# A change to a kernel

A Trainium2 kernel in raw Bass for eight cores. Each change is traced through the code before it is run; then its result is given, and at the end why.

## The inputs

From the reference program:

~~~python
D_MODEL = 1024
BATCH = 8
SEQ = 8192
DEPTH = 1
DEC_BATCH = 16
DEC_SEQ = 4096
PAST_LEN = 128
GRID_W = 64
N_MEM = 256
F_GROUPS = 4
F_GROUP_DIM = 96
F_WIDTH = F_GROUPS * F_GROUP_DIM
NA_HEADS = 6
NA_HEAD_DIM = 64
NA_WIDTH = NA_HEADS * NA_HEAD_DIM
CA_HEADS = 4
CA_HEAD_DIM = 64
CA_WIDTH = CA_HEADS * CA_HEAD_DIM
NA_KH_MAX = 8
NA_KW = 16
NA_QBLK = 16
NA_KBLK = 32
N_BRANCH = 3
IN_SPLITS = (F_WIDTH, F_WIDTH, 3 * NA_WIDTH, NA_WIDTH, CA_WIDTH, CA_WIDTH, N_BRANCH * D_MODEL)
IN_WIDTH = F_WIDTH * 2 + NA_WIDTH * 4 + CA_WIDTH * 2 + N_BRANCH * D_MODEL
EPS = 1e-6
NEG = -1e30
kernel_name = "hybrid_fnet_natten_memory_encoder"
def setup_inputs(seed: int = 0) -> dict:
    key = jax.random.key(seed)
    ks = jax.random.split(key, 16)
    f32 = jnp.float32
    nrm = lambda k, shape, s: jax.random.normal(k, shape, f32) * s
    return {
        "x_prompt": nrm(ks[0], (BATCH, SEQ, D_MODEL), 1.0),
        "x_sample": nrm(ks[1], (DEC_BATCH, DEC_SEQ, D_MODEL), 1.0),
        "mem_prompt": nrm(ks[2], (BATCH, N_MEM, D_MODEL), 1.0),
        "mem_sample": nrm(ks[3], (DEC_BATCH, N_MEM, D_MODEL), 1.0),
        "g_norm": 1.0 + nrm(ks[4], (DEPTH, D_MODEL), 0.02),
        "w_in": nrm(ks[5], (DEPTH, D_MODEL, IN_WIDTH), D_MODEL ** -0.5),
        "na_rpb": nrm(ks[6], (DEPTH, NA_HEADS, 2 * NA_KH_MAX - 1, 2 * NA_KW - 1), 0.1),
        "g_mem": 1.0 + nrm(ks[7], (DEPTH, D_MODEL), 0.02),
        "w_mem_kv": nrm(ks[8], (DEPTH, D_MODEL, 2 * CA_WIDTH), D_MODEL ** -0.5),
        "w_f_out": nrm(ks[9], (DEPTH, F_WIDTH, D_MODEL), F_WIDTH ** -0.5),
        "w_na_out": nrm(ks[10], (DEPTH, NA_WIDTH, D_MODEL), NA_WIDTH ** -0.5),
        "w_ca_out": nrm(ks[11], (DEPTH, CA_WIDTH, D_MODEL), CA_WIDTH ** -0.5),
        "w_out": nrm(ks[12], (DEPTH, D_MODEL, D_MODEL), D_MODEL ** -0.5),
        "g_final": 1.0 + nrm(ks[13], (D_MODEL,), 0.02),
    }
~~~

## The kernel

This version passes the check below. Parts that the changes do not touch are left out, as marked.

~~~python
import numpy as np
from contextlib import ExitStack
import concourse.bass as bass
import concourse.mybir as mybir
from concourse.bass_utils import run_bass_kernel_spmd
F32 = mybir.dt.float32
BF16 = mybir.dt.bfloat16
AF = mybir.ActivationFunctionType
ALU = mybir.AluOpType
D = 1024
EPS = 1e-6
NCORES = 8
# ... lines 13 to 18 stand in the diff
    def __len__(self):
        return len(self.a)
    def push(self, x):
# ... lines 22 to 50 left out
class Pool:
    def __init__(self, name, aps, psum=False, fifo=False):
        self.name = name
        self.aps = aps
        self.psum = psum
        self.fifo = fifo
        self.free = [(0.0, i) for i in range(len(aps))]
        self.prev = [[] for _ in aps]
        self.waiting = []
        self.nseq = 0
        self.nextseq = 0
class Tile:
    __slots__ = ('pool', 'buf', 'seq', 'w', 'r', 'users', 'left', 'fin', 'free_t', 'prev', 'ap', 'sem')
    def __init__(self, pool=None, ap=None, sem=None):
        self.pool = pool
        self.ap = ap
        self.buf = None
        self.w = []
        self.r = []
        self.users = []
        self.left = 0
        self.fin = 0.0
        self.free_t = 0.0
        self.prev = []
        self.sem = sem
        self.seq = 0
        if pool is not None:
            self.seq = pool.nseq
            pool.nseq += 1
    @property
    def a(self):
        return self.ap if self.pool is None else self.pool.aps[self.buf]
class Unit:
    __slots__ = ('eng', 'fns', 'deps', 'cost', 'sem', 'hint', 'tiles', 'writes', 'nbytes', 'users', 'ndep', 'ready', 'fin', 'done', 'dl')
class Trk:
    ENG = ['pe', 'act', 'dve', 'pool', 'sp']
    DMA_RATE = 300e3
    DMA_LAT = 2.2
    def __init__(self, nc, es):
        self.nc = nc
        self.es = es
        self.psem = {e: es.enter_context(nc.semaphore('prog_' + e)) for e in ['pe', 'act', 'dve', 'pool']}
        self.dsem = {}
        self.units = []
        self.hint = 0.0
    def hop(self, a, b):
        if a.sem is not None:
# ... lines 98 to 101 left out
    def op(self, eng, fns, cost, reads=(), writes=(), adds=(), alloc=(), after=(), dma=None, nbytes=0, hint=None):
        u = Unit()
        uid = len(self.units)
        deps = set(after)
        for t in reads:
            deps.update(t.w)
            if t.pool is not None and t.pool.psum:
                deps.update(t.r)
        for t in writes:
            deps.update(t.w)
            deps.update(t.r)
        deps.discard(uid)
        tiles = []
        for t in list(reads) + list(writes) + list(adds) + list(alloc):
            if t not in tiles:
                tiles.append(t)
        for t in reads:
            t.r.append(uid)
        for t in writes:
            t.w = [uid]
            t.r = []
        for t in adds:
            t.w.append(uid)
        for t in tiles:
            t.users.append(uid)
        u.eng = eng
        u.fns = fns if isinstance(fns, list) else [fns]
        u.deps = deps
        u.cost = cost
        u.sem = dma
        u.nbytes = nbytes
        u.hint = self.hint if hint is None else hint
        u.tiles = tiles
        u.writes = list(writes) + list(adds)
        u.users = []
        u.fin = None
        u.done = False
        self.units.append(u)
        return uid
    def dma(self, eng, out, in_, nbytes, sem, reads=(), writes=(), adds=(), after=(), hint=None):
        fn = lambda e, out=out, in_=in_: e.dma_start(out=out(), in_=in_())
# ... lines 143 to 148 stand in the diff
        t.buf = buf
# ... lines 150 to 156 stand in the diff
        E = self.ENG
        for i, u in enumerate(U):
            u.ndep = len(u.deps)
# ... lines 160 to 163 left out
        for i in range(n - 1, -1, -1):
# ... lines 165 to 170 left out
            if u.sem is not None:
# ... lines 172 to 182 left out
        left = n
        busy = {e: 0.0 for e in E}
        while left:
# ... lines 186 to 205 left out
            late = 0.0
            blocked = None
            need = [t for t in u.tiles if t.pool is not None and t.buf is None]
            picks = []
            for t in need:
                p = t.pool
                if (p.fifo and t.seq != p.nextseq + len([x for x in picks if x[0].pool is p])) or len(p.free) <= len([x for x in picks if x[0].pool is p]):
                    blocked = p
                    break
                skip = [x[1] for x in picks if x[0].pool is p]
                f = min(x for x in p.free if x not in skip)
                picks.append((t, f))
                if t in u.writes and f[0] > late:
                    late = f[0]
            if blocked is not None:
                blocked.waiting.append(i)
                continue
# ... lines 223 to 226 left out
                pe_.push((late, d, i))
                continue
            woken = []
            for t, f in picks:
                p = t.pool
                p.free.remove(f)
                t.buf = f[1]
                t.free_t = f[0]
                t.prev = p.prev[f[1]]
                if p.fifo:
                    p.nextseq += 1
                    woken.append(p)
            if u.sem is not None:
                dma_free = max(dma_free, st) + u.nbytes / self.DMA_RATE
                fin = dma_free + self.DMA_LAT
                free_at[e] = st + (0.7 if e == 'pool' else 0.08)
            else:
                fin = st + u.cost
# ... lines 245 to 278 left out
    def emit(self):
# ... lines 280 to 283 left out
        for u in U:
            if u.sem is not None:
                name, t = u.sem
                u.sem = name if t is None else '%s_%d' % (name, t.buf)
                if u.sem not in self.dsem:
                    self.dsem[u.sem] = self.es.enter_context(nc.semaphore('d_' + u.sem))
# ... lines 290 to 292 left out
        for e in self.ENG:
            for i in order[e]:
                u = U[i]
                if u.sem is not None:
                    dcnt[u.sem] += 16
                    tok[i] = (u.sem, dcnt[u.sem])
# ... lines 299 to 302 left out
        for e in self.ENG:
            L = lists[e]
            wd = {}
            for i in order[e]:
# ... lines 307 to 317 left out
                for k, v in need.items():
# ... lines 319 to 321 left out
                    sem = self.psem[k] if k in self.psem else self.dsem[k]
                    L.append(lambda en, sem=sem, v=v: en.wait_ge(sem, v))
                for fn in u.fns[:-1]:
                    L.append(fn)
                if u.sem is not None:
                    sem = self.dsem[u.sem]
                    L.append(lambda en, fn=u.fns[-1], sem=sem: fn(en).then_inc(sem, 16))
                else:
                    sem = self.psem[e]
                    L.append(lambda en, fn=u.fns[-1], sem=sem: fn(en).then_inc(sem, 1))
            for k, v in list(cnt.items()) + list(dcnt.items()):
                if v > 0 and wd.get(k, 0) < v:
                    wd[k] = v
                    sem = self.psem[k] if k in self.psem else self.dsem[k]
                    L.append(lambda en, sem=sem, v=v: en.wait_ge(sem, v))
# ... lines 337 to 357 left out
def c_act(n):
    return 0.172 + n / 1200.0
def c_dve(n, per=1.0):
    return 0.155 + n / (960.0 * per)
def c_mm(n):
    return max(n, 62) / 2400.0 + 0.0025
KINDS = {
# ... lines 365 to 367 left out
def _consts():
# ... lines 369 to 373 left out
    for kind, L, nb in (('p', 128, 1), ('s', 64, 2)):
        H = L // 2 + 1
        N = 64 * L
# ... lines 377 to 384 left out
        c['f1_' + kind] = f.astype(np.float32)
        cc = np.arange(64)[:, None, None]
        k = np.arange(H)[None, :, None] + L * np.arange(64)[None, None, :]
        th = 2 * np.pi * ((cc * k) % N) / N
# ... lines 389 to 397 stand in the diff
        out.append((i // 49) * 96 + i % 49)
    for i in range(188):
        out.append((i // 47) * 96 + 96 - (1 + i % 47))
    return np.array(out)
def _build_etabs(rpb):
    kc = np.arange(64)[:, None]
    qc = np.arange(64)[None, :]
# ... lines 405 to 419 left out
def build_nc():
    nc = bass.Bass("TRN2", target_bir_lowering=False)
    dt_in = lambda name, shape: nc.dram_tensor(name, list(shape), F32, kind="ExternalInput").ap()
    xp = dt_in("xp", [8192, D])
    xs = dt_in("xs", [2, 4096, D])
    mem = dt_in("mem", [3, 256, D])
    gn = dt_in("gn", [128, 8])
    gmm = dt_in("gmm", [128, 8])
    gfin = dt_in("gfin", [128, D])
    w_in = dt_in("w_in", [D, 5888])
# ... lines 430 to 433 left out
    w_o = dt_in("w_o", [D, D])
    cst = {k: dt_in("c_" + k, v.shape) for k, v in _consts().items()}
# ... lines 436 to 439 left out
    kmd = nc.dram_tensor("kmd", [3, 128, 512], BF16).ap()
    vmd = nc.dram_tensor("vmd", [3, 128, 520], BF16).ap()
    with ExitStack() as es:
# ... lines 443 to 451 stand in the diff
        banks += [es.enter_context(nc.psum_tensor("ps%d" % i, [128, 512], F32))[:] for i in range(4)]
# ... lines 453 to 466 stand in the diff
            o = sm[0]
            sm[0] += (nbytes + 31) // 32 * 32
            return static(name, o, shape, dt)
        ident = small('ident', 256, [128, 128], BF16)
        gn_t = small('gn_t', 32, [128, 8], F32)
        gmm_t = small('gmm_t', 32, [128, 8], F32)
        sgn = small('sgn', 4, [128, 1], F32)
        mh = small('mh', 4, [128, 1], F32)
        SS = Pool('ss', [small('ss%d' % i, 4, [128, 1], F32).ap for i in range(4)])
        RD = Pool('rden', [small('rd%d' % i, 24, [128, 6], F32).ap for i in range(4)])
        o_KM = sm[0]
        f1 = {k: static('f1_' + k, o_KM + 256 * i, [128, 128], BF16) for i, k in enumerate(('p', 's'))}
        o = o_Y
        Wf1 = static('Wf1', o, [128, 8, 384], BF16); o += 6144
        cs96 = static('cs96', o, [96, 98], BF16); o += 224
# ... lines 482 to 487 left out
        def copy_op(eng, out, in_, n, reads, writes=(), adds=(), per=1.0, hint=None, scale=None):
# ... lines 489 to 496 left out
            return 'act' if cp_ctr[0] % 2 else 'dve'
        def load_cast(dst, dst_ap, src, rows, w, eng, scale=None, scale_tile=None, hint=None):
            s = Tile(X1)
# ... lines 500 to 511 stand in the diff
            T.op('pe', [lambda e, k=k: e.transpose(out=bv()[:, k, :], in_=xn.a[:, k * 128:(k + 1) * 128], identity=ident.a) for k in range(8)],
                 8 * c_mm(128), reads=[xn, ident], writes=[b], alloc=[hT])
            dst = (lambda: hT.a) if dst_ap is None else dst_ap
            if eng == 'act':
                T.op('act', lambda e: e.activation(out=dst(), in_=bv(), func=AF.Copy), c_act(1024), reads=[b], adds=[hT])
            else:
                T.op('dve', lambda e: e.tensor_copy(out=dst(), in_=bv()), c_dve(1024, 2.0), reads=[b], adds=[hT])
        def transpose_dma(dst, dst_ap, src, src_ap, nbytes, sem):
            T.op('sp', lambda e: e.dma_start_transpose(out=dst_ap(), in_=src_ap()), 0.0, reads=[src], writes=[dst], dma=(sem, dst), nbytes=2 * nbytes)
# ... lines 521 to 528 stand in the diff
            b = bank()
            wt = Tile(WFT)
            bv = lambda b=b: b.a.bitcast(BF16).rearrange("p (k t) -> p k t", k=8)
            T.op('pe', [lambda e, k=k, g=g, bv=bv: e.transpose(out=bv()[0:96, g, :], in_=Wf1.a[:, k, g * 96:(g + 1) * 96], identity=ident.a) for g in range(4)],
                 4 * c_mm(128), reads=[Wf1, ident], writes=[b], alloc=[wt])
            copy_op(alt(), lambda wt=wt: wt.a, lambda bv=bv: bv()[0:96, 0:4, :], 512, [b], writes=[wt])
            b2 = bank()
            T.op('pe', [lambda e, g=g, wt=wt, b2=b2: e.matmul(b2.a[:, g * 98:(g + 1) * 98], lhsT=wt.a[:, g, :], rhs=cs96.a, start=True, stop=True) for g in range(4)],
                 4 * c_mm(98), reads=[wt, cs96], writes=[b2])
            copy_op(alt(), lambda k=k: Wp.a[:, k, :].rearrange("p (ri g j) -> p g ri j", ri=2, g=4), lambda b2=b2: b2.a[:, 0:392].rearrange("p (g ri j) -> p g ri j", g=4, ri=2), 392, [b2], adds=[Wp])
# ... lines 539 to 552 stand in the diff
            T.hint = hint
# ... lines 554 to 563 stand in the diff
            for hp in range(2):
                b = bank()
                T.op('pe', [lambda e, k=k, hp=hp, b=b: e.matmul(b.a[:, 0:256], lhsT=Wkv.a[:, k, hp * 128:(hp + 1) * 128], rhs=mt.a[:, k, :], start=(k == 0), stop=(k == 7)) for k in range(8)],
                     8 * c_mm(256), reads=[mt, Wkv], writes=[b], alloc=[kt])
# ... lines 568 to 574 left out
            T.dma('sp', lambda: kmd[mi], lambda: kt.a.rearrange("p a b -> p (a b)"), 131072, ('kmd%d' % mi, None), reads=[kt], writes=[kmdt[mi]])
            T.dma('sp', lambda: vmd[mi], lambda: vt.a.rearrange("p a b c -> p (a b c)"), 133120, ('vmd%d' % mi, None), reads=[vt], writes=[vmdt[mi]])
        kmdt = [Tile() for _ in range(3)]
# ... lines 578 to 594 stand in the diff
                if half == 0:
                    pp = Tile(PAIR)
# ... lines 597 to 609 stand in the diff
            L, H = KINDS[kind]['L'], KINDS[kind]['H']
            nb = 128 // L
            S = 64 * L
            col0 = 0 if kind == 'p' else 8192
            Gs = []
            T.hint = base
            for q in range(2):
                G = Tile(G_pool[q])
                Gs.append(G)
                for c0 in range(0, 98, 4):
                    nch = min(4, 98 - c0)
# ... lines 621 to 624 left out
            for q in range(2):
                G = Gs[q]
                Y = Tile(Y_pool)
                for bb in range(nb):
                    for k0 in range(0, H, 4):
# ... lines 630 to 643 left out
                        if a1 > a0:
                            stop = L - a1
                            copy_op(alt(), lambda yv=yv, a0=a0, stop=stop: yv()[:, ::-1, ::-1, L - a0:stop:-1], lambda b=b, nk=nk, a0=a0, a1=a1, k0=k0: b.a[0:98, 0:nk * 128].rearrange("p (k d q) -> p d q k", k=nk, d=2)[:, :, :, a0 - k0:a1 - k0], (a1 - a0) * 128, [b], adds=[Y])
                T.dma('sp', lambda q=q: yT[q * 98:(q + 1) * 98, col0:col0 + 8192], lambda Y=Y: Y.a[0:98, 0, :], 98 * 16384, ('yTd', None), reads=[Y], adds=[ydt[kind]])
                for gi in range(2):
# ... lines 649 to 655 stand in the diff
        for mi in range(3):
            memory(mi, 130.0 + 12 * mi)
        early = [Wf1, cs96, Wkv]
        pools0 = {}
        def uids_of(*names):
            out = []
            for i, u in enumerate(T.units):
                for t in u.tiles:
                    if (t.pool is not None and t.pool.name in names) or (t.pool is None and t.sem in names):
                        out.append(i)
                        break
# ... lines 667 to 762 stand in the diff
            T.dma('sp', lambda: km.a.rearrange("p a b -> p (a b)"), lambda: kmd[mi], 131072, ('KmT', None), reads=[kmdt[mi]], writes=[km])
            T.dma('sp', lambda: vm.a.rearrange("p a b c -> p (a b c)"), lambda: vmd[mi], 133120, ('Vm', None), reads=[vmdt[mi]], writes=[vm])
            yk = ydt['p'] if mi == 0 else ydt['s']
# ... lines 766 to 784 stand in the diff
                T.op('dve', lambda e: e.scalar_tensor_tensor(out=th.a[:, 0:n], in0=th.a[:, 0:n], scalar=1.0, in1=b.a[:, 0:n], op0=ALU.add, op1=ALU.mult), c_dve(n), reads=[b, th], writes=[th])
            def attend_out(bo, nh, th, dst):
                n = nh * 64
# ... lines 788 to 792 left out
                T.op('dve', lambda e: e.tensor_tensor(out=hd(ab), in0=ov()[:, :, 0:64], in1=hd(th), op=ALU.mult), c_dve(n), reads=[bo, th], writes=[ab])
                transpose_dma(dst, lambda: dst.a, ab, lambda: ab.a[:, 0:n], n * 256, dst.pool.name)
            def tile(t):
# ... lines 796 to 802 stand in the diff
                elif t < 2:
                    taus = [0, 1, 2, 3]
                else:
                    taus = [nt - 4, nt - 3, nt - 2, nt - 1]
                Ps = []
                for tau in taus:
                    small_ = len(taus) == 5 and tau == t + 2
                    kt = K[tau]
# ... lines 811 to 833 left out
                bo = bank()
                nk = len(taus)
                T.op('pe', [lambda e, hh=hh, i=i, tau=tau: e.matmul(bo.a[:, hh * 65:(hh + 1) * 65], lhsT=Ps[i].a[:, (hh % 2) * 3 + hh // 2, :], rhs=V[tau].a[:, hh, :], start=(i == 0), stop=(i == nk - 1)) for hh in range(6) for i, tau in enumerate(taus)],
# ... lines 837 to 849 stand in the diff
                fns = []
                for hp in range(2):
# ... lines 852 to 856 left out
                for par in range(2):
                    bb = (b0, b1)[par]
                    T.op('act', lambda e, bb=bb, par=par: e.activation(out=pc.a[:, par * 512:(par + 1) * 512], in_=bb.a, func=AF.Exp, scale=0.125), c_act(512), reads=[bb], adds=[pc])
                bo2 = bank()
                T.op('pe', [lambda e, hh=hh, ck=ck: e.matmul(bo2.a[:, hh * 65:(hh + 1) * 65], lhsT=pc.a[:, ((hh % 2) * 4 + (hh // 2) * 2 + ck) * 128:((hh % 2) * 4 + (hh // 2) * 2 + ck + 1) * 128], rhs=vm.a[:, ck, hh, :], start=(ck == 0), stop=(ck == 1)) for hh in range(4) for ck in range(2)],
# ... lines 862 to 868 stand in the diff
                yb = Tile(YB)
# ... lines 870 to 889 stand in the diff
                             nkc * c_mm(512), reads=[act_, W_], writes=[by], after=[ug])
                        T.op('dve', lambda e, t2=t2, by=by: e.scalar_tensor_tensor(out=t2.a, in0=t2.a, scalar=1.0, in1=by.a, op0=ALU.add, op1=ALU.mult), c_dve(512), reads=[t2, by], writes=[t2])
                        if bi == 0:
# ... lines 893 to 899 left out
                for half in range(2):
                    ob = bank()
                    T.op('pe', [lambda e, k=k, half=half, ob=ob: e.matmul(ob.a, lhsT=mt.a[:, k * 128:(k + 1) * 128], rhs=Wo.a[:, k, half * 512:(half + 1) * 512], start=(k == 0), stop=(k == 7)) for k in range(8)],
                         8 * c_mm(512), reads=[mt, Wo], writes=[ob])
# ... lines 904 to 911 stand in the diff
                    front(t)
                if t >= 3:
                    T.hint = t_B + (g0 + t - 2) * T0
# ... lines 915 to 941 left out
    shared.update(_build_etabs(np.asarray(na_rpb, dtype=np.float32)[0]))
# ... lines 943 to 953 left out
~~~

## The check

Each version is built for the chip and then run in the instruction-level simulator with its race detector on. The run must end, and the outputs must be finite and agree with the reference within bounds. A version can fail by a data race, a semaphore race, a deadlock, NaN or inf, wrong values, a read of memory that it has not written, or a refusal by the build. The simulator fills memory that was never written with NaN and refuses most reads of bytes that still belong to an earlier tile. The race detector takes semaphore waits and drains, with what follows from them, as order. Queue order serves between TensorE's matmuls and transposes, except in the row-tile case below; on another engine it does not order a compute instruction's write after an earlier compute instruction's read, whatever the distance. It also counts as data races, when nothing orders them, two engines on one PSUM bank and 32-partition quadrant, reads included; two matmuls from different row tiles of one tiling mode into one bank and quadrant; and two Pool instructions in which different Q7 cores both read or both write the same 16 partitions, the cores being counted from each operand's start partition. A wait on an engine's compute instruction covers its earlier compute instructions. Most reads of SBUF or PSUM bytes last written under another tensor's name are refused, padding included.

## Change 1, to the kernel above

~~~diff
--- before.py
+++ after.py
@@ -13,6 +13,7 @@
 GM_OFF = 2432
 OFF = dict(gf=0, q=384, k=768, v=1152, gna=1536, qca=1920, gca=2176)
 BASE = 16512
+EPSCOL = 32.0 * EPS ** 0.5
 class Heap:
     def __init__(self):
         self.a = []
@@ -143,6 +144,8 @@
         return self.op(eng, fn, 0.0, reads=reads, writes=writes, adds=adds, after=after, dma=sem, nbytes=nbytes, hint=hint)
     def occupy(self, pool, buf, uids):
         uids = sorted(set(uids))
+        if not uids:
+            return
         pool.free = [x for x in pool.free if x[1] != buf]
         t = Tile()
         t.pool = pool
@@ -150,7 +153,6 @@
         t.users = list(uids)
         for i in uids:
             self.units[i].tiles.append(t)
-        return t
     def _order(self):
         U = self.units
         n = len(U)
@@ -389,9 +391,14 @@
         top = np.stack([np.cos(th), -np.sin(th)], 2)
         bot = np.stack([np.sin(th), np.cos(th)], 2)
         c['r_' + kind] = np.concatenate([top, bot], 0).reshape(128, H * 2 * 64).astype(np.float32)
+    c = {k: _half(v) for k, v in c.items()}
     c['sgn'] = np.concatenate([np.ones(64), -np.ones(64)]).reshape(128, 1).astype(np.float32)
-    c['ident'] = np.eye(128, dtype=np.float32)
+    c['ident'] = _half(np.eye(128))
     return c
+def _half(a):
+    u = np.ascontiguousarray(a, dtype=np.float32).view(np.uint32).astype(np.uint64)
+    u = ((u + 0x7FFF + ((u >> 16) & 1)) >> 16).astype(np.uint16)
+    return np.ascontiguousarray(u).view(np.float32)
 def _f_perm():
     out = []
     for i in range(196):
@@ -443,9 +450,15 @@
         T = Trk(nc, es)
         def at(name, off, shape, dt):
             return nc.alloc_sbuf_tensor_at(name, list(shape), dt, offset=BASE + off)
+        places = []
+        def size(shape, dt):
+            return int(np.prod(shape[1:])) * (2 if dt == BF16 else 4)
         def static(name, off, shape, dt):
+            places.append((name, off, size(shape, dt)))
             return Tile(ap=at(name, off, shape, dt)[:], sem=name)
         def pool(name, offs, shape, dt, **k):
+            for o in offs:
+                places.append((name, o, size(shape, dt)))
             return Pool(name, [at('%s_%d' % (name, i), o, shape, dt)[:] for i, o in enumerate(offs)], **k)
         pair_t = [es.enter_context(nc.psum_tensor("pp%d" % i, [128, 1024], F32)) for i in range(2)]
         banks = [p[:, i * 512:(i + 1) * 512] for p in pair_t for i in range(2)]
@@ -453,14 +466,15 @@
         PS = Pool('ps', banks, psum=True)
         PAIR = Pool('pair', [p[:] for p in pair_t], psum=True)
         bank = lambda: Tile(PS)
-        o_D, o_G, o_X, o_XN, o_HT, o_WP, o_Y, o_R, o_SM = 0, 50176, 100352, 124928, 131072, 137216, 143488, 176256, 209664
+        o_D, o_G, o_X, o_J, o_XN, o_HT, o_WP, o_Y, o_R, o_SM = 0, 50176, 100352, 120992, 123040, 129184, 137344, 143616, 176384, 209664
         D_pool = pool('Dsp', [o_D], [128, 196, 2, 64], BF16)
         G_pool = [pool('G%d' % q, [o_G + q * 25088], [128, 128, 98], BF16) for q in range(2)]
         Y_pool = pool('Yst', [o_Y], [128, 2, 8192], BF16)
         R_pool = pool('R', [o_R], [128, 2, 65 * 2 * 64], BF16)
-        X1 = pool('x1', [o_X + 4096 * i for i in range(6)], [128, D], F32)
+        X1 = pool('x1', [o_X + 4128 * i for i in range(5)], [128, D + 1], F32)
         XN1 = pool('xn1', [o_XN + 2048 * i for i in range(3)], [128, D], BF16)
         HT1 = pool('h1T', [o_HT + 2048 * i for i in range(3)], [128, 8, 128], BF16)
+        junk = static('junk', o_J, [128, D + 1], BF16)
         Wp = static('Wp', o_WP, [128, 8, 392], BF16)
         sm = [o_SM]
         def small(name, nbytes, shape, dt):
@@ -500,12 +514,15 @@
             T.dma('sp', lambda: s.a[0:rows, 0:w], lambda: src, rows * w * 4, ('x1', s), writes=[s], hint=hint)
             rd = [s] + ([scale_tile] if scale_tile is not None else [])
             copy_op(eng, dst_ap, lambda: s.a[0:rows, 0:w], w, rd, adds=[dst], per=2.0, hint=hint, scale=scale)
-        def rms(x, xn, alloc=()):
+        def rms(x, jk, alloc=()):
             ss = Tile(SS)
-            T.op('act', lambda e: e.activation(out=xn.a, in_=x.a, func=AF.Square, scale=1.0 / 32, accum_out=ss.a), c_act(1024) + 0.2, reads=[x], writes=[xn, ss], alloc=alloc)
-            T.op('dve', lambda e: e.tensor_scalar(out=ss.a, in0=ss.a, scalar1=EPS, scalar2=None, op0=ALU.add), 0.16, reads=[ss], writes=[ss])
-            T.op('pool', lambda e: e.tensor_tensor(out=ss.a, in0=ss.a, in1=mh.a, op=ALU.pow), 0.56, reads=[ss, mh], writes=[ss])
+            T.op('act', lambda e: e.activation(out=jk.a, in_=x.a, func=AF.Square, scale=1.0 / 32, accum_out=ss.a), c_act(1024) + 0.2, reads=[x], writes=[jk, ss], alloc=alloc)
+            T.op('pool', lambda e: e.tensor_tensor(out=ss.a, in0=ss.a, in1=mh.a, op=ALU.pow), 0.62, reads=[ss, mh], writes=[ss])
             return ss
+        def init(p, fn, hint=None):
+            for i in range(len(p.aps)):
+                t0 = Tile(p)
+                T.op('pool', lambda e, t0=t0: fn(e, t0), 0.3, writes=[t0], hint=hint)
         def transpose_h(xn, hT, eng, dst_ap=None, adds=()):
             b = bank()
             bv = lambda: b.a.bitcast(BF16).rearrange("p (k t) -> p k t", k=8)
@@ -521,8 +538,9 @@
         T.hint = -100.0
         T.op('dve', lambda e: e.memset(mh.a, -0.5), 0.1, writes=[mh])
         T.dma('sp', lambda: gn_t.a, lambda: gn[:, :], 4096, ('gn', None), writes=[gn_t])
-        load_cast(ident, lambda: ident.a, cst['ident'][:, :], 128, 128, 'dve')
-        load_cast(cs96, lambda: cs96.a, cst['cs96'][:, :], 96, 98, 'dve')
+        T.dma('sp', lambda: ident.a.bitcast(F32), lambda: cst['ident'][:, :], 32768, ('ident', None), writes=[ident])
+        T.dma('sp', lambda: cs96.a.bitcast(F32), lambda: cst['cs96'][:, :], 18816, ('cs96', None), writes=[cs96])
+        init(X1, lambda e, t: e.memset(t.a[:, D:D + 1], EPSCOL), -100.0)
         for k in range(8):
             load_cast(Wf1, lambda k=k: Wf1.a[:, k, :], w_in[k * 128:(k + 1) * 128, 0:384], 128, 384, alt(), scale=gn_t.a[:, k:k + 1], scale_tile=gn_t)
         for k in range(8):
@@ -539,14 +557,11 @@
         T.dma('sp', lambda: sgn.a, lambda: cst['sgn'][:, :], 512, ('sgn', None), writes=[sgn], hint=20.0)
         T.dma('sp', lambda: gmm_t.a, lambda: gmm[:, :], 4096, ('gmm', None), writes=[gmm_t], hint=20.0)
         for k in ('p', 's'):
-            load_cast(f1[k], lambda k=k: f1[k].a, cst['f1_' + k][:, :], 128, 128, 'dve', hint=60.0)
-        def load_R(kind, hint):
-            H = KINDS[kind]['H']
-            n = H * 128
-            R = Tile(R_pool)
-            for o in range(0, n, 1024):
-                w = min(1024, n - o)
-                load_cast(R, lambda o=o, w=w: R.a[:, 0, o:o + w], cst['r_' + kind][:, o:o + w], 128, w, 'dve', hint=hint)
+            T.dma('sp', lambda k=k: f1[k].a.bitcast(F32), lambda k=k: cst['f1_' + k][:, :], 32768, ('f1' + k, None), writes=[f1[k]], hint=60.0)
+        def load_R(pool_, kind, hint):
+            n = KINDS[kind]['H'] * 128
+            R = Tile(pool_)
+            T.dma('sp', lambda: R.a[:, 0, 0:n].bitcast(F32), lambda: cst['r_' + kind][:, :], n * 256, ('R' + kind, None), adds=[R], hint=hint)
             T.op('dve', lambda e: e.tensor_scalar(out=R.a[:, 1, 0:n], in0=R.a[:, 0, 0:n], scalar1=sgn.a[:, 0:1], scalar2=None, op0=ALU.mult), c_dve(n, 4.0), reads=[R, sgn], adds=[R], hint=hint)
             return R
         def memory(mi, hint):
@@ -554,10 +569,10 @@
             mt = Tile(MT)
             for i in range(2):
                 x = Tile(X1)
-                T.dma('sp', lambda x=x: x.a, lambda i=i: mem[mi, i * 128:(i + 1) * 128, :], 524288, ('x1', x), writes=[x])
+                T.dma('sp', lambda x=x: x.a[:, 0:D], lambda i=i: mem[mi, i * 128:(i + 1) * 128, :], 524288, ('x1', x), writes=[x])
                 xn = Tile(XN1)
-                ss = rms(x, xn)
-                T.op('dve', lambda e, x=x, xn=xn, ss=ss: e.tensor_scalar(out=xn.a, in0=x.a, scalar1=ss.a, scalar2=None, op0=ALU.mult), c_dve(1024, 1.7), reads=[x, ss], writes=[xn])
+                ss = rms(x, junk)
+                T.op('dve', lambda e, x=x, xn=xn, ss=ss: e.tensor_scalar(out=xn.a, in0=x.a[:, 0:D], scalar1=ss.a, scalar2=None, op0=ALU.mult), c_dve(1024, 1.7), reads=[x, ss], writes=[xn])
                 transpose_h(xn, mt, 'dve', dst_ap=lambda i=i: mt.a[:, :, i * 128:(i + 1) * 128])
             kt = Tile(KMT)
             vt = Tile(VMT)
@@ -578,17 +593,17 @@
         vmdt = [Tile() for _ in range(3)]
         xp_c = xp.rearrange("(r c) d -> c r d", c=64)
         xs_c = xs.rearrange("b (r c) d -> c (b r) d", c=64)
-        TA = 2.1
+        TA = 1.85
         def stage_A(kind, base):
             Dt = Tile(D_pool)
             src = xp_c if kind == 'p' else xs_c
             for c in range(64):
                 T.hint = base + (c + 1) * TA
                 x = Tile(X1)
-                T.dma('sp', lambda x=x: x.a, lambda c=c: src[c], 524288, ('x1', x), writes=[x])
+                T.dma('sp', lambda x=x: x.a[:, 0:D], lambda c=c: src[c], 524288, ('x1', x), writes=[x])
                 xn = Tile(XN1)
-                ss = rms(x, xn)
-                T.op('dve', lambda e, x=x, xn=xn, ss=ss: e.tensor_scalar(out=xn.a, in0=x.a, scalar1=ss.a, scalar2=None, op0=ALU.mult), c_dve(1024, 1.7), reads=[x, ss], writes=[xn])
+                ss = rms(x, junk)
+                T.op('dve', lambda e, x=x, xn=xn, ss=ss: e.tensor_scalar(out=xn.a, in0=x.a[:, 0:D], scalar1=ss.a, scalar2=None, op0=ALU.mult), c_dve(1024, 1.7), reads=[x, ss], writes=[xn])
                 h = Tile(HT1)
                 transpose_h(xn, h, 'dve')
                 half = c % 2
@@ -597,13 +612,13 @@
                 T.op('pe', [lambda e, k=k, h=h, pp=pp, half=half: e.matmul(pp.a[:, half * 512:half * 512 + 392], lhsT=h.a[:, k, :], rhs=Wp.a[:, k, :], start=(k == 0), stop=(k == 7)) for k in range(8)],
                      8 * c_mm(392), reads=[h, Wp], adds=[pp])
                 if half == 1:
-                    eng = 'act' if (c // 2) % 2 else 'dve'
+                    eng = 'dve' if (c // 2) % 3 == 0 else 'act'
                     dst = lambda c=c: Dt.a.rearrange("p j ri c -> p ri j c")[:, :, :, c - 1:c + 1]
                     srcp = lambda pp=pp: pp.a.rearrange("p (c x) -> p c x", c=2)[:, :, 0:392].rearrange("p c (ri j) -> p ri j c", ri=2)
                     if eng == 'act':
-                        T.op('act', lambda e, dst=dst, srcp=srcp: e.activation(out=dst(), in_=srcp(), func=AF.Copy), 1.9, reads=[pp], adds=[Dt])
+                        T.op('act', lambda e, dst=dst, srcp=srcp: e.activation(out=dst(), in_=srcp(), func=AF.Copy), 0.86, reads=[pp], adds=[Dt])
                     else:
-                        T.op('dve', lambda e, dst=dst, srcp=srcp: e.tensor_copy(out=dst(), in_=srcp()), 1.9, reads=[pp], adds=[Dt])
+                        T.op('dve', lambda e, dst=dst, srcp=srcp: e.tensor_copy(out=dst(), in_=srcp()), 0.98, reads=[pp], adds=[Dt])
             return Dt
         ydt = {'p': Tile(), 's': Tile()}
         def stage_F(kind, Dt, R, base):
@@ -649,7 +664,7 @@
                     r0 = 196 + (2 * q + gi) * 47
                     T.dma('sp', lambda r0=r0: yT[r0:r0 + 48, col0:col0 + 8192], lambda Y=Y, gi=gi: Y.a[1 + 49 * gi:49 + 49 * gi, 1, :], 48 * 16384, ('yTm%d' % gi, None), reads=[Y], writes=[ydt[kind]])
         t_F = 64 * TA + 25.0
-        Rp = load_R('p', t_F - 20)
+        Rp = load_R(R_pool, 'p', t_F - 20)
         Dp = stage_A('p', 15.0)
         for k in range(8):
             load_cast(Wkv, lambda k=k: Wkv.a[:, k, :], w_kv[k * 128:(k + 1) * 128, :], 128, 512, alt(), scale=gmm_t.a[:, k:k + 1], scale_tile=gmm_t, hint=120.0)
@@ -667,96 +682,96 @@
             return out
         T.occupy(Y_pool, 0, uids_of('Wf1', 'cs96', 'Wkv', 'WfT', 'memT', 'kmt', 'vmt'))
         stage_F('p', Dp, Rp, t_F + 45)
-        Rs = load_R('s', t_F + 100)
+        RS_pool = pool('Rs', [o_R], [128, 2, 33 * 2 * 64], BF16)
+        T.occupy(RS_pool, 0, uids_of('R'))
+        Rs = load_R(RS_pool, 's', t_F + 100)
         Ds = stage_A('s', t_F + 15)
         t_F2 = t_F + 15 + 64 * TA
         stage_F('s', Ds, Rs, t_F2 + 45)
-        uD = uids_of('Dsp')
-        uG = [uids_of('G0'), uids_of('G1')]
-        uXW = uids_of('xn1', 'h1T', 'Wp')
+        first = list(places)
+        known = {}
+        def users_at(off, n):
+            names = frozenset(x[0] for x in first if x[1] < off + n and off < x[1] + x[2])
+            if names not in known:
+                known[names] = uids_of(*names) if names else []
+            return known[names]
+        def later(name, off, shape, dt):
+            p = pool(name, [off], shape, dt)
+            T.occupy(p, 0, users_at(off, size(shape, dt)))
+            return Tile(p)
+        def pool2(name, offs, shape, dt, **k):
+            p = pool(name, offs, shape, dt, **k)
+            for i, o in enumerate(offs):
+                T.occupy(p, i, users_at(o, size(shape, dt)))
+            return p
         for i in range(4):
             T.occupy(PS, i, uids_of('pair'))
-        uY = uids_of('Yst')
-        uR = uids_of('R')
-        uF1 = uids_of('f1_p', 'f1_s')
-        def later(name, off, shape, dt, uids):
-            p = pool(name, [off], shape, dt)
-            T.occupy(p, 0, uids)
-            t = Tile(p)
-            return t
-        def pool2(name, offs, shape, dt, uids, **k):
-            p = pool(name, offs, shape, dt, **k)
-            for i in range(len(offs)):
-                T.occupy(p, i, uids[i] if isinstance(uids[0], list) else uids)
-            return p
-        Win = [later('Win%d' % k, (o_D + 11008 * k) if k < 4 else (o_G + 25088 * ((k - 4) // 2) + 11008 * (k % 2)), [128, 5504], BF16, uD if k < 4 else uG[(k - 4) // 2]) for k in range(8)]
-        Wo = later('Wo', o_XN, [128, 8, D], BF16, uXW)
-        gf_t = later('gf_t', o_Y + 28672, [128, D], F32, uY)
-        Wf = later('Wf', o_Y, [128, 3, D], BF16, uY)
-        Wn = later('Wn', o_Y + 6144, [128, 3, D], BF16, uY)
-        Wc = later('Wc', o_Y + 12288, [128, 2, D], BF16, uY)
-        Tful = later('Tful', o_Y + 16384, [128, 6, 14, 64], BF16, uY)
-        Tm2 = later('Tm2', o_Y + 27136, [128, 6, 2, 64], BF16, uY)
+        WinA = [later('WinA%d' % k, o_D + 4864 * k, [128, 2432], BF16) for k in range(8)]
+        WinB = [later('WinB%d' % k, o_G + 512 + 6144 * k if k < 4 else o_G + 25088 + 6144 * (k - 4), [128, 3072], BF16) for k in range(8)]
+        Wo = later('Wo', o_R, [128, 8, D], BF16)
+        Tful = later('Tful', o_R + 16896, [128, 6, 14, 64], BF16)
+        Tm2 = later('Tm2', o_R + 27648, [128, 6, 2, 64], BF16)
+        gf_t = later('gf_t', o_R + 29184, [128, D], F32)
+        Wf = later('Wf', o_Y, [128, 3, D], BF16)
+        Wn = later('Wn', o_Y + 6144, [128, 3, D], BF16)
+        Wc = later('Wc', o_Y + 12288, [128, 2, D], BF16)
         t_W = t_F2 + 30
         T.hint = t_W
         wh = [t_W]
         def load_w(tile, dst, src, nk, ncols, scale=None, scale_t=None, col0=0):
             for k in range(nk):
-                for o in range(0, ncols, 1024 if ncols == D else 918):
-                    w = min(1024 if ncols == D else 918, ncols - o)
+                for o in range(0, ncols, 1024):
+                    w = min(1024, ncols - o)
                     wh[0] += 0.5
                     t = tile[k] if isinstance(tile, list) else tile
                     load_cast(t, lambda t=t, k=k, o=o, w=w: dst(t, k)[:, o:o + w], src[k * 128:(k + 1) * 128, col0 + o:col0 + o + w], 128, w, alt(),
                               scale=(scale_t.a[:, k:k + 1] if scale_t is not None else scale), scale_tile=scale_t, hint=wh[0])
-        load_w(Wo, lambda t, k: t.a[:, k, :], w_o, 8, D, scale=0.5)
-        load_w(Win, lambda t, k: t.a, w_in, 8, 5504, scale_t=gn_t, col0=384)
         n = 6 * 14 * 64
+        T.hint = t_F + 130
+        T.dma('sp', lambda: gf_t.a, lambda: gfin[:, :], 524288, ('gf', None), writes=[gf_t])
         for o in range(0, n, 896):
             s = Tile(X1)
-            wh[0] += 0.5
-            T.hint = wh[0]
             T.dma('sp', lambda s=s: s.a[:, 0:896], lambda o=o: ebd[:, o:o + 896], 458752, ('x1', s), writes=[s])
             T.op('act', lambda e, s=s, o=o: e.activation(out=Tful.a.rearrange("p h j q -> p (h j q)")[:, o:o + 896], in_=s.a[:, 0:896], func=AF.Exp), c_act(896), reads=[s], adds=[Tful])
         T.op('dve', lambda e: e.tensor_copy(out=Tm2.a, in_=Tful.a[:, :, 10:12, :]), c_dve(768, 2.0), reads=[Tful], writes=[Tm2])
         T.op('dve', lambda e: e.memset(Tm2.a[0:64, :, 1, :], 0.0), 0.4, writes=[Tm2])
+        load_w(WinA, lambda t, k: t.a, w_in, 8, 2432, scale_t=gn_t, col0=384)
+        load_w(WinB, lambda t, k: t.a, w_in, 8, 3072, scale_t=gn_t, col0=2816)
         load_w(Wf, lambda t, k: t.a[:, k, :], w_f, 3, D, scale=0.5)
         load_w(Wn, lambda t, k: t.a[:, k, :], w_n, 3, D, scale=0.5)
         load_w(Wc, lambda t, k: t.a[:, k, :], w_c, 2, D, scale=0.5)
-        T.dma('sp', lambda: gf_t.a, lambda: gfin[:, :], 524288, ('gf', None), writes=[gf_t], hint=wh[0])
-        uX = uids_of('x1')
-        XE = pool2('xe', [o_R], [128, D], F32, uR)
-        HT = pool2('hT', [o_R + 4096 + 2048 * i for i in range(4)], [128, 8, 128], BF16, uR)
-        XN = pool2('xn', [o_R + 12288], [128, D], BF16, uR)
-        PC = pool2('Pc', [o_R + 14336], [128, D], BF16, uR)
-        P4 = pool2('Pn', [o_R + 16384 + 1536 * i for i in range(6)], [128, 6, 128], BF16, uR, fifo=True)
-        P5 = pool2('P5', [o_R + 25600], [128, 6, 128], BF16, uR)
-        VR = pool2('Vr', [o_R + 27136 + 800 * i for i in range(6)], [128, 6, 65], BF16, uR)
-        KT = pool2('kT', [o_D + 44032 + 768 * i for i in range(6)], [128, 3, 128], BF16, uD)
-        QT = pool2('qT', [o_D + 48640, o_D + 49408, o_R + 31936], [128, 384], BF16, [uD, uD, uR])
-        TH = pool2('th', [o_G + 22016, o_G + 23552, o_G + 47104], [128, 384], F32, [uG[0], uG[0], uG[1]])
-        AB = pool2('act_b', [o_G + 48640, o_G + 49408], [128, 384], BF16, uG[1])
-        YB = pool2('ybuf', [o_XN + 16384, o_XN + 17152], [128, 384], BF16, uXW)
-        XL = pool2('xl', [o_X, o_X + 4096], [128, D], F32, uX)
-        T2 = pool2('th2', [o_X + 8192 + 2048 * i for i in range(4)], [128, 512], F32, uX)
-        MG = pool2('mrg', [o_X + 16384], [128, D], BF16, uX)
-        MTP = pool2('mT', [o_X + 18432], [128, D], BF16, uX)
-        FT = pool2('FT', [o_X + 20480 + 2048 * i for i in range(2)], [128, 3, 128], BF16, uX)
-        NT = pool2('NT', [o_X + 21248 + 2048 * i for i in range(2)], [128, 3, 128], BF16, uX)
-        CT = pool2('CT', [o_X + 22016 + 2048 * i for i in range(2)], [128, 2, 128], BF16, uX)
-        KM = pool2('KmT', [o_KM], [128, 2, 256], BF16, uF1)
-        VM = pool2('Vm', [o_KM + 1024], [128, 2, 4, 65], BF16, uF1)
-        def init(p, fn):
-            for i in range(len(p.aps)):
-                t0 = Tile(p)
-                T.op('pool', lambda e, t0=t0: fn(e, t0), 0.5, writes=[t0], hint=t_W)
-        init(VR, lambda e, t: e.memset(t.a[:, :, 64:65], 1.0))
-        init(P5, lambda e, t: e.memset(t.a, 0.0))
+        load_w(Wo, lambda t, k: t.a[:, k, :], w_o, 8, D, scale=0.5)
+        KT = pool2('kT', [o_D + 38912 + 768 * i for i in range(6)], [128, 3, 128], BF16)
+        TH = pool2('th', [o_D + 43520 + 1536 * i for i in range(3)], [128, 384], F32)
+        AB = pool2('act_b', [o_D + 48128 + 768 * i for i in range(2)], [128, 384], BF16)
+        XE = pool2('xe', [o_J], [128, D + 1], F32)
+        XN = pool2('xn', [o_J + 4128], [128, D + 1], BF16)
+        HT = pool2('hT', [o_J + 6208 + 2048 * i for i in range(4)], [128, 8, 128], BF16)
+        P5 = pool2('P5', [o_J + 14400], [128, 6, 128], BF16)
+        PC = pool2('Pc', [o_J + 15936], [128, D], BF16)
+        YB = pool2('ybuf', [o_J + 17984 + 768 * i for i in range(2)], [128, 384], BF16)
+        QT = pool2('qT', [o_J + 19520, o_J + 20288, o_D + 49664], [128, 384], BF16)
+        VR = pool2('Vr', [o_Y + 16384 + 800 * i for i in range(6)], [128, 6, 65], BF16)
+        P4 = pool2('Pn', [o_Y + 21184 + 1536 * i for i in range(6)], [128, 6, 128], BF16, fifo=True)
+        FT = pool2('FT', [o_Y + 30400, o_J + 21056], [128, 3, 128], BF16)
+        NT = pool2('NT', [o_Y + 31168, o_J + 21824], [128, 3, 128], BF16)
+        CT = pool2('CT', [o_Y + 31936, o_R + 16384], [128, 2, 128], BF16)
+        XL = pool2('xl', [o_X + 4128 * i for i in range(2)], [128, D + 1], F32)
+        T2 = pool2('th2', [o_X + 8256 + 2048 * i for i in range(4)], [128, 512], F32)
+        MG = pool2('mrg', [o_X + 16448], [128, D], BF16)
+        MTP = pool2('mT', [o_X + 18496], [128, D], BF16)
+        KM = pool2('KmT', [o_KM], [128, 2, 256], BF16)
+        VM = pool2('Vm', [o_KM + 1024], [128, 2, 4, 65], BF16)
+        init(VR, lambda e, t: e.memset(t.a[:, :, 64:65], 1.0), t_W)
+        init(P5, lambda e, t: e.memset(t.a, 0.0), t_W)
+        init(XE, lambda e, t: e.memset(t.a[:, D:D + 1], EPSCOL), t_W)
+        init(XL, lambda e, t: e.memset(t.a[:, D:D + 1], EPSCOL), t_W)
         T0 = 30.0
         t_B = wh[0] + 20
-        def mm8(b, n, h, col, off=0):
-            return [lambda e, k=k: e.matmul(b.a[:, off:off + n], lhsT=h.a[:, k, :], rhs=Win[k].a[:, col:col + n], start=(k == 0), stop=(k == 7)) for k in range(8)]
+        def mm8(b, n, h, col, off=0, W=WinA):
+            return [lambda e, k=k: e.matmul(b.a[:, off:off + n], lhsT=h.a[:, k, :], rhs=W[k].a[:, col:col + n], start=(k == 0), stop=(k == 7)) for k in range(8)]
         def mmf(b, h, col, nch):
-            return [lambda e, k=k, ch=ch: e.matmul(b.a[:, ch * 128:(ch + 1) * 128], lhsT=Win[k].a[:, col + ch * 128:col + (ch + 1) * 128], rhs=h.a[:, k, :], start=(k == 0), stop=(k == 7)) for ch in range(nch) for k in range(8)]
+            return [lambda e, k=k, ch=ch: e.matmul(b.a[:, ch * 128:(ch + 1) * 128], lhsT=WinA[k].a[:, col + ch * 128:col + (ch + 1) * 128], rhs=h.a[:, k, :], start=(k == 0), stop=(k == 7)) for ch in range(nch) for k in range(8)]
         def run_seq(xa, ya, yc0, nt, mi, g0):
             km, vm = Tile(KM), Tile(VM)
             T.hint = t_B + (g0 + 0.3) * T0
@@ -766,19 +781,19 @@
             H, K, V = {}, {}, {}
             def front(t):
                 x = Tile(XE)
-                T.dma('sp', lambda: x.a, lambda: xa[t * 128:(t + 1) * 128, :], 524288, ('xe', x), writes=[x])
+                T.dma('sp', lambda: x.a[:, 0:D], lambda: xa[t * 128:(t + 1) * 128, :], 524288, ('xe', x), writes=[x])
                 xn = Tile(XN)
                 h = H[t] = Tile(HT)
                 ss = rms(x, xn, alloc=[h])
-                T.op('dve', lambda e: e.tensor_scalar(out=xn.a, in0=x.a, scalar1=ss.a, scalar2=None, op0=ALU.mult), c_dve(1024, 1.7), reads=[x, ss], writes=[xn])
-                transpose_dma(h, lambda: h.a, xn, lambda: xn.a, 262144, 'hT')
+                T.op('dve', lambda e: e.tensor_scalar(out=xn.a[:, 0:D], in0=x.a[:, 0:D], scalar1=ss.a, scalar2=None, op0=ALU.mult), c_dve(1024, 1.7), reads=[x, ss], writes=[xn])
+                transpose_dma(h, lambda: h.a, xn, lambda: xn.a[:, 0:D], 262144, 'hT')
                 kt = K[t] = Tile(KT)
                 b = bank()
-                T.op('pe', mmf(b, h, OFF['k'], 3), 24 * c_mm(128), reads=[h] + Win, writes=[b], alloc=[kt])
+                T.op('pe', mmf(b, h, OFF['k'], 3), 24 * c_mm(128), reads=[h] + WinA, writes=[b], alloc=[kt])
                 copy_op('act', lambda: kt.a.rearrange("p c t -> p (c t)"), lambda: b.a[:, 0:384], 384, [b], writes=[kt])
                 v = V[t] = Tile(VR)
                 b2 = bank()
-                T.op('pe', mm8(b2, 384, h, OFF['v']), 8 * c_mm(384), reads=[h] + Win, writes=[b2], alloc=[v])
+                T.op('pe', mm8(b2, 384, h, OFF['v']), 8 * c_mm(384), reads=[h] + WinA, writes=[b2], alloc=[v])
                 copy_op('dve', lambda: v.a[:, :, 0:64], lambda: b2.a[:, 0:384].rearrange("p (h d) -> p h d", h=6), 384, [b2], writes=[v])
             def gate(b, n, th):
                 T.op('act', lambda e: e.activation(out=th.a[:, 0:n], in_=b.a[:, 0:n], func=AF.Tanh, scale=0.5), c_act(n), reads=[b], writes=[th])
@@ -796,7 +811,7 @@
                 h = H[t]
                 q = Tile(QT)
                 b = bank()
-                T.op('pe', mmf(b, h, OFF['q'], 3), 24 * c_mm(128), reads=[h] + Win, writes=[b], alloc=[q])
+                T.op('pe', mmf(b, h, OFF['q'], 3), 24 * c_mm(128), reads=[h] + WinA, writes=[b], alloc=[q])
                 copy_op('act', lambda: q.a, lambda b=b: b.a[:, 0:384], 384, [b], writes=[q])
                 if 2 <= t <= nt - 3:
                     taus = [t - 2, t - 1, t, t + 1, t + 2]
@@ -837,13 +852,13 @@
                      6 * nk * 0.031, reads=Ps + [V[tau] for tau in taus], writes=[bo])
                 th = Tile(TH)
                 b = bank()
-                T.op('pe', mm8(b, 384, h, OFF['gna']), 8 * c_mm(384), reads=[h] + Win, writes=[b], alloc=[th])
+                T.op('pe', mm8(b, 384, h, OFF['gna']), 8 * c_mm(384), reads=[h] + WinA, writes=[b], alloc=[th])
                 gate(b, 384, th)
                 n_ = Tile(NT)
                 attend_out(bo, 6, th, n_)
                 qc = Tile(QT)
                 b = bank()
-                T.op('pe', mmf(b, h, OFF['qca'], 2), 16 * c_mm(128), reads=[h] + Win, writes=[b], alloc=[qc])
+                T.op('pe', mmf(b, h, OFF['qca'], 2), 16 * c_mm(128), reads=[h] + WinA, writes=[b], alloc=[qc])
                 copy_op('act', lambda: qc.a[:, 0:256], lambda b=b: b.a[:, 0:256], 256, [b], writes=[qc])
                 b0, b1 = bank(), bank()
                 pc = Tile(PC)
@@ -862,7 +877,7 @@
                      8 * 0.031, reads=[pc, vm], writes=[bo2])
                 th = Tile(TH)
                 b = bank()
-                T.op('pe', mm8(b, 256, h, OFF['gca']), 8 * c_mm(256), reads=[h] + Win, writes=[b], alloc=[th])
+                T.op('pe', mm8(b, 256, h, OFF['gca']), 8 * c_mm(256), reads=[h] + WinA, writes=[b], alloc=[th])
                 gate(b, 256, th)
                 c_ = Tile(CT)
                 attend_out(bo2, 4, th, c_)
@@ -870,20 +885,20 @@
                 T.dma('sp', lambda: yb.a.rearrange("p (c t) -> p c t", c=3), lambda: yT[0:384, yc0 + t * 128:yc0 + (t + 1) * 128].rearrange("(c p) t -> p c t", p=128), 98304, ('yb', yb), reads=[yk], writes=[yb])
                 th2_ = Tile(TH)
                 b = bank()
-                T.op('pe', mmf(b, h, OFF['gf'], 3), 24 * c_mm(128), reads=[h] + Win, writes=[b], alloc=[th2_])
+                T.op('pe', mmf(b, h, OFF['gf'], 3), 24 * c_mm(128), reads=[h] + WinA, writes=[b], alloc=[th2_])
                 gate(b, 384, th2_)
                 f_ = Tile(FT)
                 T.op('dve', lambda e: e.tensor_tensor(out=f_.a.rearrange("p c t -> p (c t)"), in0=yb.a, in1=th2_.a, op=ALU.mult), c_dve(384), reads=[yb, th2_], writes=[f_])
                 xl = Tile(XL)
-                T.dma('sp', lambda: xl.a, lambda: xa[t * 128:(t + 1) * 128, :], 524288, ('xl', xl), writes=[xl])
+                T.dma('sp', lambda: xl.a[:, 0:D], lambda: xa[t * 128:(t + 1) * 128, :], 524288, ('xl', xl), writes=[xl])
                 mrg = Tile(MG)
                 for half in range(2):
                     acc = None
                     for bi, (act_, W_, nkc) in enumerate(((f_, Wf, 3), (n_, Wn, 3), (c_, Wc, 2))):
-                        col = GM_OFF + bi * 1024 + half * 512
+                        col = bi * 1024 + half * 512
                         t2 = Tile(T2)
                         bg = bank()
-                        ug = T.op('pe', mm8(bg, 512, h, col), 8 * c_mm(512), reads=[h] + Win, writes=[bg], alloc=[t2])
+                        ug = T.op('pe', mm8(bg, 512, h, col, W=WinB), 8 * c_mm(512), reads=[h] + WinB, writes=[bg], alloc=[t2])
                         T.op('act', lambda e, t2=t2, bg=bg: e.activation(out=t2.a, in_=bg.a, func=AF.Tanh, scale=0.5), c_act(512), reads=[bg], writes=[t2])
                         by = bank()
                         T.op('pe', [lambda e, kc=kc, by=by, act_=act_, W_=W_, half=half, nkc=nkc: e.matmul(by.a, lhsT=act_.a[:, kc, :], rhs=W_.a[:, kc, half * 512:(half + 1) * 512], start=(kc == 0), stop=(kc == nkc - 1)) for kc in range(nkc)],
@@ -904,8 +919,8 @@
                     T.op('dve', lambda e, half=half, ob=ob: e.tensor_tensor(out=xl.a[:, half * 512:(half + 1) * 512], in0=xl.a[:, half * 512:(half + 1) * 512], in1=ob.a, op=ALU.add), c_dve(512), reads=[xl, ob], writes=[xl])
                 junk = Tile(XN)
                 ss = rms(xl, junk)
-                T.op('dve', lambda e: e.scalar_tensor_tensor(out=xl.a, in0=xl.a, scalar=ss.a, in1=gf_t.a, op0=ALU.mult, op1=ALU.mult), c_dve(1024) + 0.07, reads=[xl, ss, gf_t], writes=[xl])
-                T.dma('pool', lambda: ya[t * 128:(t + 1) * 128, :], lambda: xl.a, 524288, ('out', xl), reads=[xl])
+                T.op('dve', lambda e: e.scalar_tensor_tensor(out=xl.a[:, 0:D], in0=xl.a[:, 0:D], scalar=ss.a, in1=gf_t.a, op0=ALU.mult, op1=ALU.mult), c_dve(1024) + 0.07, reads=[xl, ss, gf_t], writes=[xl])
+                T.dma('pool', lambda: ya[t * 128:(t + 1) * 128, :], lambda: xl.a[:, 0:D], 524288, ('out', xl), reads=[xl])
             for t in range(nt + 3):
                 if t < nt:
                     T.hint = t_B + (g0 + t + 1) * T0
~~~

### Trace

**Step 1. The diff, hunk by hunk.**
- `EPSCOL` is added, a constant for a 1025th column.
- `occupy` returns early on an empty list and no longer returns the tile.
- `_consts` packs matrices as bf16 pairs inside fp32 words (`_half`).
- `places`/`size` record every static and pool range.
- The layout moves: `o_J`, `o_XN`, `o_HT`, `o_WP`, `o_Y`, `o_R`. `X1` goes from 6 slots to 5 of `[128, D + 1]` fp32, pitch 4128. A static `junk` `[128, D + 1]` bf16 appears.
- `rms` writes its squares to `jk`, and the DVE epsilon add goes. `init` moves up.
- `ident`, `cs96`, `f1` and `R` come by direct DMA through a bitcast.
- `memory` and `stage_A` call `rms(x, junk)`; the evacuation engine split changes.
- `Rs` gets its own pool on `o_R`.
- `Win` becomes `WinA`/`WinB`, and most second-phase pools move. Call sites slice `0:D`.

**Step 2. Epsilon by column.** Is the sum still right? `scale=1.0 / 32` on `32.0 * EPS ** 0.5` squares to EPS, so `accum_out` holds mean square plus 1e-6. The column is written by `init(X1, ...)`, under the same names `x1_0` to `x1_4`. Loads write `0:D` or less, so column 1024 keeps its value. Each init tile is the slot's previous occupant, which `t.prev = p.prev[f[1]]` passes on to later occupants. The wait-building lines that use it are left out; nothing printed contradicts the order.

**Step 3. Removed DVE add.** It stood between ACT's `accum_out` and Pool's `pow`. Pool's op now has `reads=[ss, mh], writes=[ss]`, so its deps include ACT's uid directly. The wait moves from DVE to ACT, and nothing is lost.

**Step 4. Packed constants.** `ident` is `[128, 64]` fp32 in DRAM against 128 bf16 bitcast to 64 words. `cs96` is 96 × 98 × 2 = 18816 bytes, as stated. `R` has n = H·128 bf16, which is n/2 words, and n·256 bytes over 128 partitions. The shapes agree; rounding to bf16 is what the cast did before. The low half is the first element in memory order, so `view` keeps the order.

**Step 5. First-phase layout in bytes.** `X1`: 100352 + 5·4128 = 120992 = `o_J`; each slot uses 4100 of 4128. `XN1`: 123040 + 6144 = 129184 = `o_HT`. `HT1` ends at 135328, below 137344. `Wp`: 137344 + 8·392·2 = 143616 = `o_Y`.
`junk` starts at 120992 and takes 1025·2 = 2050 bytes, so it ends at 123042. `o_XN` is 123040. The last `junk` element, column 1024, is therefore the two bytes at 123040, which are element 0 of `xn1_0`. All go through `at(...)` with the same `BASE`, so the overlap is real.

**Step 6. Does any instruction touch the shared bytes?** `rms` issues `e.activation(out=jk.a, in_=x.a, ...)` with no slice. `x.a` has 1025 columns and `junk.a` has 1025, so every call in `memory` and `stage_A` writes column 1024. `xn1_0` is written whole by DVE (`out=xn.a`, 1024 columns from byte 123040) and read by PE in `transpose_h` as `xn.a[:, 0:128]` at k = 0. Both touch element 0.

**Step 7. Would the allocator refuse it?** The base kernel already laid `Wf1`, `cs96` and others over `Yst` at `o_Y` through the same `alloc_sbuf_tensor_at`, so overlapping placement is accepted. An ACT write starting on an even byte address with bf16 is legal.

**Step 8. Is there an order between them?** Dependencies are kept per tile: `deps.update(t.w)` and `t.r` for `junk` or for the `XN1` tile. No tile covers both. `occupy` for first-phase ranges names only the `Y`, `R` and `pair` regions, and `users_at` serves only the second phase.
Take stage A with the first tiles, supposing tile 0 takes slot 0:
- rms 0 writes `junk` on ACT, then Pool, then DVE writes `xn1_0` (ordered through `ss`), then PE transposes.
- rms 1 on ACT waits for its x DMA, an `ss` slot (4 of them) and earlier `junk` users, which are ACT itself. None of these is DVE's write of `xn1_0` for tile 0, nor PE's read of it.
- rms 2 is in the same position.

A middle trip: tile 30 reuses a slot after tile 27, and DVE waits for PE there. rms 31 needs x slot history from tile 26 and `ss` history from about tile 27, so it is still unordered against tile 30's DVE write and PE read. The last trips repeat that. ACT's evacuation ops wait on older PE work, not on the newest xn. Incidental waits could order single pairs, but across 64 + 64 + 6 calls, with one in three using slot 0, they cannot order all.

**Step 9. What the failure is called.** If rms 1 lands after DVE's write and before PE reads, PE would also read bytes last written under `junk`, and the value would be wrong in column 0. Yet the unordered write-write pair comes before that read: the ACT write meets DVE's earlier unwaited write, or DVE meets ACT's. The Trainium skill says the engines are independent and unsynchronized concurrent access to one memory is a hazard, so nothing implicit supplies order.

**Step 10. The remaining layout.** Region J: `xe` 4100 ≤ 4128, `xn` 4128 + 2050 = 6178 ≤ 6208, on to NT at 22592, absolute 143584 < 143616. Region Y: VR to 21184, P4 to 30400, CT ends 32448 < 32768. Region R: CT ends 16896, Tful 27648, Tm2 29184, `gf_t` 33280, absolute 209664. Region D: QT ends 50432, under WinB's start at 50688. Region X: MTP ends 20544 < 20640. These fit, so the same 2050-byte row was given room everywhere but at `o_J`. `mm8` with `WinB` drops `GM_OFF` and loads from 384 + 2432 = 2816, which agrees.

**Step 11. Weighing.** The certain fault is `junk`'s 1025th column lying on `xn1_0`, written by ACT with no dependency on DVE's writes or PE's reads there. A wrong value is possible at the same bytes but follows the unordered write. The forecast is a data race in SBUF during the first phase.

Verdict before the run: it fails with a data race (chance of passing: 4 in 100).

### Result

The version failed with a data race.

~~~text
RaceCondition: Single-core race (core 0)
WRITE(xn1_0_53) without proper synchronization with prior op WRITE(junk_59) which is Activation instruction #8, but this WRITE is only synchronized with Activation instructions through #5.
Prior Instruction I-42433 : ACT Activation out=[dt.bfloat16@junk_59_set:[[1025, 128], [1, 1025]], dt.float32@ss1_67_set:[[1, 128], [1, 1]]] in=[dt.float32@x1_4_52_set:[[1025, 128], [1, 1025]], 0, 0.03125, 0] func=ActivationFunctionType.Square  update:S[prog_act]++1
Current Instruction I-50760 : DVE TensorScalarPtr out=[dt.bfloat16@xn1_0_53_set:[[1024, 128], [1, 1024]]] in=[dt.float32@x1_3_51_set:[[1025, 128], [1, 1024]], dt.float32@ss0_66_set:[[1, 128], [1, 1]]] op0=AluOpType.mult reverse0=False op1=AluOpType.bypass reverse1=False apply_transpose=False is_tensor_scalar_addr=False is_scalar_tensor_tensor=False is_tensor_tensor_scan=False negate_second_output=False  update:S[prog_dve]++1
~~~

## Trying a fix

Step 5 found this fault: junk_59 is ACT's `out=jk.a`, Activation #8, and xn1_0_53 is DVE's write, synchronized only through #5. A repair can separate the ranges; moving `o_XN` and `o_HT` up 32 bytes does so, keeps 32-byte alignment and leaves `EPSCOL` intact.

~~~diff
--- before.py
+++ after.py
@@ -467,5 +467,5 @@
         PAIR = Pool('pair', [p[:] for p in pair_t], psum=True)
         bank = lambda: Tile(PS)
-        o_D, o_G, o_X, o_J, o_XN, o_HT, o_WP, o_Y, o_R, o_SM = 0, 50176, 100352, 120992, 123040, 129184, 137344, 143616, 176384, 209664
+        o_D, o_G, o_X, o_J, o_XN, o_HT, o_WP, o_Y, o_R, o_SM = 0, 50176, 100352, 120992, 123072, 129216, 137344, 143616, 176384, 209664
         D_pool = pool('Dsp', [o_D], [128, 196, 2, 64], BF16)
         G_pool = [pool('G%d' % q, [o_G + q * 25088], [128, 128, 98], BF16) for q in range(2)]
~~~

`junk` now ends at 123042, below `xn1_0` at 123072; `XN1` ends at 129216 and `HT1` at 135360, below `Wp` at 137344. Second-phase pools start from `o_J` and find earlier users by range, so they follow. The remaining risk is `init(X1, ...)`: early loads may take slots between its memsets, leaving one column 1024 unwritten. That depends on left-out scheduler lines, and it weighs moderately. Chance of passing: 72 in 100.

The patched version read memory that it had not written, or went out of bounds.

~~~text
RuntimeError: Attempt to read data for sbuf tensor xl_1_154 (id: 117) accessed memory that's potentially conflicting with
  - x1_1_49 (line 452, 
~~~

### A second try, on top of the first

The race is gone and a fault it hid now shows. The message, cut after "line 452,", refuses a read of `xl_1_154` over bytes of `x1_1_49`. Both start at `o_X + 4128`; the load of `xl` rewrites only `0:D`, so likely column 1024, read by `rms(xl, junk)`, was never written as `xl_1`. `init` makes one independent tile per slot, and nothing makes the `xl` load follow it. When `x1` frees both slots, that load can take one between the two Pool memsets, and the second memset then reuses the other. Change 1's `init(XL, ...)` set this off; `XE`, `X1`, `VR` and `P5` share the slip. A repair can cover every slot before any other tile gets one: one unit holding all slots, and a dependency on it for every later unit of that pool.

~~~diff
--- before.py
+++ after.py
@@ -61,4 +61,5 @@
         self.nseq = 0
         self.nextseq = 0
+        self.init = []
 class Tile:
     __slots__ = ('pool', 'buf', 'seq', 'w', 'r', 'users', 'left', 'fin', 'free_t', 'prev', 'ap', 'sem')
@@ -117,4 +118,6 @@
             if t not in tiles:
                 tiles.append(t)
+                if t.pool is not None:
+                    deps.update(t.pool.init)
         for t in reads:
             t.r.append(uid)
@@ -521,7 +524,6 @@
             return ss
         def init(p, fn, hint=None):
-            for i in range(len(p.aps)):
-                t0 = Tile(p)
-                T.op('pool', lambda e, t0=t0: fn(e, t0), 0.3, writes=[t0], hint=hint)
+            ts = [Tile(p) for _ in p.aps]
+            p.init = [T.op('pool', [lambda e, t0=t0: fn(e, t0) for t0 in ts], 0.3 * len(ts), writes=ts, hint=hint)]
         def transpose_h(xn, hT, eng, dst_ap=None, adds=()):
             b = bank()
~~~

The picker gives one unit's tiles distinct slots, so all 5 `X1`, 6 `VR` and 2 `XL` slots are written under their own names, and later users cannot be placed before that unit. It needs only slots freed by earlier units, so no cycle arises. The remaining risk is left-out scheduler handling of a unit with several tiles, or another fault in the new second-phase layout. Chance of passing: 82 in 100.

The patched version passed the check.

The run confirms that separated ranges and a single init unit per pool together pass; neither hunk group was run without the other fix's lines except the layout line, and the patched version was not run on a chip. It cures both faults. That a load came between the two memsets rests on left-out ordering lines. The price is that no slot of such a pool is initialised or used until all its slots are free.

## Why change 1 failed

The first deciding rule is the check's: two engines' writes to one SBUF byte need a wait between them. `T.op` takes dependencies from Tile objects and `after=`, so overlapping addresses under two objects get none unless `occupy` ties them, and nothing ties `junk` to `xn1_0`. Before the change the squares went into `xn` itself, 1024 wide, under the same Tile as DVE's later write.

The second rule is also the check's: most reads of bytes last written under another tensor's name are refused. The printed allocator gives a tile `f = min(x for x in p.free if x not in skip)`, which does not bind the second init tile to the second slot. Before the change `xl` had 1024 columns and its load wrote them all, so no init was needed.

On a chip the first fault could give a wrong result: the Trainium skill's overview says that the engines run in parallel and calls unsynchronised access a real hazard. A late ACT write between DVE's write and PE's transpose would leave about 1e-6 in element 0 (not run). The second would likely read the epsilon column that `x1` left at the same bytes.

The trace in hindsight. Step 5 decided the first fault, and steps 6 and 8 gave the instructions and the missing dependency. The message confirms the ACT and DVE writes and the missing wait, though it does not show PE's read. Step 7's reading of the allocation is borne out, since the version built and ran.

Step 2 has no ground for "Each init tile is the slot's previous occupant": the allocator ties no init tile to a slot. The first try's run bears this out for `XL`, where a read of `xl_1` met bytes that had not been written under that name. It does not show that an `X1` slot missed its column. Step 10 checked byte ranges and column offsets only, so it could not see this.

The byte sums of steps 5 and 10 recount correctly. The patched version leaves no such choice to the scheduler.

To carry over. When a row grows by one column in a hand-placed SBUF layout, add start plus full row bytes for every buffer, scratch outputs included, and compare with the next offset, since dependencies kept per tile object do not see overlapping addresses. If the new column is written once per slot, check that every slot gets that write before any other tile can take it.
